# A change to a kernel

A Trainium2 kernel in raw Bass for eight cores. Each change is traced through the code before it is run; then its result is given, and at the end why.

## The reference

~~~python
import math
import jax, jax.numpy as jnp
from jax import lax
import numpy as np
D_MODEL = 1024
BATCH = 4
SEQ = 4096
DEPTH = 1
DA_HEADS = 8
DA_HEAD_DIM = D_MODEL // DA_HEADS // 2
DA_V_DIM = 2 * DA_HEAD_DIM
DA_QK_WIDTH = DA_HEADS * 2 * DA_HEAD_DIM
DA_V_WIDTH = DA_HEADS * DA_V_DIM
Q_BLOCK = 128
ML_HEADS = 4
ML_V_DIM = D_MODEL // ML_HEADS
ML_QK_DIM = ML_V_DIM // 2
ML_QK_WIDTH = ML_HEADS * ML_QK_DIM
ML_V_WIDTH = ML_HEADS * ML_V_DIM
ML_CHUNK = 64
CONV_WIDTH = 4
N_BRANCHES = 2
D_FF = 4 * D_MODEL
EPS = 1e-6
SPLIT_SIZES = (DA_QK_WIDTH, DA_QK_WIDTH, DA_V_WIDTH,
               ML_QK_WIDTH, ML_QK_WIDTH, ML_V_WIDTH, 2 * ML_HEADS, ML_V_WIDTH,
               N_BRANCHES * D_MODEL)
D_IN = int(sum(SPLIT_SIZES))
SPLIT_POINTS = [int(s) for s in np.cumsum(SPLIT_SIZES)[:-1]]
def rms_norm(x, g):
    xf = x.astype(jnp.float32)
    y = xf * lax.rsqrt(jnp.mean(xf * xf, axis=-1, keepdims=True) + EPS)
    return (y * g.astype(jnp.float32)).astype(x.dtype)
def head_rms(x):
    return x * lax.rsqrt(jnp.mean(x * x, axis=-1, keepdims=True) + EPS)
def alibi_slopes(n_heads):
    return 2.0 ** (-8.0 * jnp.arange(1, n_heads + 1, dtype=jnp.float32) / n_heads)
def causal_conv(u, w, b):
    S = u.shape[1]
    up = jnp.pad(u, ((0, 0), (CONV_WIDTH - 1, 0), (0, 0)))
    out = sum(up[:, j:j + S] * w[j] for j in range(CONV_WIDTH))
    return out + b
def diff_attention(q, k, v, lam, lam_init, norm_g):
    B, S, _ = q.shape
    f32 = jnp.float32
    q = q.astype(f32).reshape(B, S, DA_HEADS, 2, DA_HEAD_DIM).transpose(0, 2, 3, 1, 4) * (DA_HEAD_DIM ** -0.5)
    k = k.astype(f32).reshape(B, S, DA_HEADS, 2, DA_HEAD_DIM).transpose(0, 2, 3, 1, 4)
    vf = v.astype(f32).reshape(B, S, DA_HEADS, DA_V_DIM).transpose(0, 2, 1, 3)
    lamf = lam.astype(f32)
    lam_full = jnp.exp(jnp.sum(lamf[0] * lamf[1])) - jnp.exp(jnp.sum(lamf[2] * lamf[3])) + lam_init
    slopes = alibi_slopes(DA_HEADS)
    key_pos = jnp.arange(S)
    n_blocks = S // Q_BLOCK
    q_blocks = q.reshape(B, DA_HEADS, 2, n_blocks, Q_BLOCK, DA_HEAD_DIM).transpose(3, 0, 1, 2, 4, 5)
    starts = jnp.arange(n_blocks) * Q_BLOCK
    def one_block(args):
        qb, start = args
        qpos = start + jnp.arange(Q_BLOCK)
        dist = qpos[:, None] - key_pos[None, :]
        causal = dist >= 0
        bias = -slopes[:, None, None] * dist.astype(f32)
        s = jnp.einsum('bhmqd,bhmkd->bhmqk', qb, k) + bias[None, :, None]
        s = jnp.where(causal, s, -jnp.inf)
        p = jax.nn.softmax(s, axis=-1)
        a = p[:, :, 0] - lam_full * p[:, :, 1]
        return jnp.einsum('bhqk,bhkd->bhqd', a, vf)
    o = lax.map(one_block, (q_blocks, starts))
    o = o.transpose(1, 0, 3, 2, 4).reshape(B, S, DA_HEADS, DA_V_DIM)
    o = head_rms(o) * (1.0 - lam_init)
    o = o.reshape(B, S, DA_V_WIDTH) * norm_g.astype(f32)
    return o.astype(v.dtype)
def mlstm(q, k, v, i_pre, f_pre, o_pre, norm_g):
    B, S, _ = q.shape
    f32 = jnp.float32
    nc = S // ML_CHUNK
    def heads(t, d):
        return t.astype(f32).reshape(B, nc, ML_CHUNK, ML_HEADS, d).transpose(1, 0, 3, 2, 4)
    def gates(t):
        return t.astype(f32).reshape(B, nc, ML_CHUNK, ML_HEADS).transpose(1, 0, 3, 2)
    qc = heads(q, ML_QK_DIM) * (ML_QK_DIM ** -0.5)
    kc = heads(k, ML_QK_DIM)
    vc = heads(v, ML_V_DIM)
    ic = gates(i_pre)
    lfc = gates(jax.nn.log_sigmoid(f_pre.astype(f32)))
    causal = jnp.tril(jnp.ones((ML_CHUNK, ML_CHUNK), dtype=bool))
    def step(carry, xs):
        C, n, m = carry
        q_, k_, v_, ig, lf = xs
        b = jnp.cumsum(lf, axis=-1)
        g = b[..., -1]
        logd = b[..., :, None] - b[..., None, :] + ig[..., None, :]
        logd = jnp.where(causal, logd, -jnp.inf)
        inter = b + m[..., None]
        m_t = jnp.maximum(inter, jnp.max(logd, axis=-1))
        sc = jnp.einsum('bhtd,bhsd->bhts', q_, k_) * jnp.exp(logd - m_t[..., None])
        w_inter = jnp.exp(inter - m_t)
        num = w_inter[..., None] * jnp.einsum('bhtd,bhde->bhte', q_, C) + jnp.einsum('bhts,bhse->bhte', sc, v_)
        den = w_inter * jnp.einsum('bhtd,bhd->bht', q_, n) + jnp.sum(sc, axis=-1)
        h = num / jnp.maximum(jnp.abs(den), jnp.exp(-m_t))[..., None]
        log_w = g[..., None] - b + ig
        m_new = jnp.maximum(g + m, jnp.max(log_w, axis=-1))
        w_s = jnp.exp(log_w - m_new[..., None])
        decay = jnp.exp(g + m - m_new)
        C_new = decay[..., None, None] * C + jnp.einsum('bhs,bhsd,bhse->bhde', w_s, k_, v_)
        n_new = decay[..., None] * n + jnp.einsum('bhs,bhsd->bhd', w_s, k_)
        return (C_new, n_new, m_new), h
    init = (jnp.zeros((B, ML_HEADS, ML_QK_DIM, ML_V_DIM), f32),
            jnp.zeros((B, ML_HEADS, ML_QK_DIM), f32),
            jnp.zeros((B, ML_HEADS), f32))
    _, hs = lax.scan(step, init, (qc, kc, vc, ic, lfc))
    h = hs.transpose(1, 0, 3, 2, 4).reshape(B, S, ML_HEADS, ML_V_DIM)
    h = head_rms(h).reshape(B, S, ML_V_WIDTH) * norm_g.astype(f32)
    h = jax.nn.sigmoid(o_pre.astype(f32)) * h
    return h.astype(v.dtype)
def setup_inputs(seed: int = 0) -> dict:
    key = jax.random.key(seed)
    ks = jax.random.split(key, 20)
    nrm = jax.random.normal
    L = DEPTH
    f_bias = jnp.linspace(3.0, 6.0, ML_HEADS)[None, :] + 0.01 * nrm(ks[3], (L, ML_HEADS))
    i_bias = 0.1 * nrm(ks[4], (L, ML_HEADS))
    return {
        "x": nrm(ks[0], (BATCH, SEQ, D_MODEL), jnp.float32),
        "norm_mix_g": 1.0 + 0.02 * nrm(ks[1], (L, D_MODEL)),
        "w_in": nrm(ks[2], (L, D_MODEL, D_IN)) * D_MODEL ** -0.5,
        "b_gates": jnp.concatenate([i_bias, f_bias], axis=-1),
        "conv_w": nrm(ks[5], (L, CONV_WIDTH, 2 * ML_QK_WIDTH)) * CONV_WIDTH ** -0.5,
        "conv_b": 0.01 * nrm(ks[6], (L, 2 * ML_QK_WIDTH)),
        "lam": 0.1 * nrm(ks[7], (L, 4, DA_HEAD_DIM)),
        "da_norm_g": 1.0 + 0.02 * nrm(ks[8], (L, DA_V_WIDTH)),
        "ml_norm_g": 1.0 + 0.02 * nrm(ks[9], (L, ML_V_WIDTH)),
        "b_merge": 0.01 * nrm(ks[10], (L, N_BRANCHES * D_MODEL)),
        "w_branch_a": nrm(ks[11], (L, DA_V_WIDTH, D_MODEL)) * DA_V_WIDTH ** -0.5,
        "w_branch_m": nrm(ks[12], (L, ML_V_WIDTH, D_MODEL)) * ML_V_WIDTH ** -0.5,
        "w_out": nrm(ks[13], (L, D_MODEL, D_MODEL)) * D_MODEL ** -0.5,
        "norm_mlp_g": 1.0 + 0.02 * nrm(ks[14], (L, D_MODEL)),
        "w_ff1": nrm(ks[15], (L, D_MODEL, D_FF)) * D_MODEL ** -0.5,
        "w_ff2": nrm(ks[16], (L, D_FF, D_MODEL)) * D_FF ** -0.5,
        "norm_final_g": 1.0 + 0.02 * nrm(ks[17], (D_MODEL,)),
    }
def reference(x, norm_mix_g, w_in, b_gates, conv_w, conv_b, lam, da_norm_g, ml_norm_g,
              b_merge, w_branch_a, w_branch_m, w_out, norm_mlp_g, w_ff1, w_ff2, norm_final_g):
    for l in range(DEPTH):
        lam_init = 0.8 - 0.6 * math.exp(-0.3 * l)
        h = rms_norm(x, norm_mix_g[l])
        proj = h @ w_in[l]
        da_q, da_k, da_v, ml_q, ml_k, ml_v, ml_if, ml_o, mg = jnp.split(proj, SPLIT_POINTS, axis=-1)
        a_out = diff_attention(da_q, da_k, da_v, lam[l], lam_init, da_norm_g[l])
        qk = jax.nn.silu(causal_conv(jnp.concatenate([ml_q, ml_k], axis=-1), conv_w[l], conv_b[l]))
        ml_qc, ml_kc = jnp.split(qk, [ML_QK_WIDTH], axis=-1)
        if_pre = ml_if + b_gates[l]
        m_out = mlstm(ml_qc, ml_kc, ml_v, if_pre[..., :ML_HEADS], if_pre[..., ML_HEADS:], ml_o, ml_norm_g[l])
        gate = jax.nn.sigmoid(mg + b_merge[l])
        g_a, g_m = jnp.split(gate, [D_MODEL], axis=-1)
        merged = g_a * (a_out @ w_branch_a[l]) + g_m * (m_out @ w_branch_m[l])
        x = x + merged @ w_out[l]
        hm = rms_norm(x, norm_mlp_g[l])
        x = x + jnp.square(jax.nn.relu(hm @ w_ff1[l])) @ w_ff2[l]
    return rms_norm(x, norm_final_g)
~~~

## The kernel

This version passes the check below. Parts that the changes do not touch are left out, as marked.

~~~python
import math
import contextlib
import numpy as np
import concourse.bass as bass
import concourse.mybir as mybir
from concourse.bass_utils import run_bass_kernel_spmd
F32 = mybir.dt.float32
BF16 = mybir.dt.bfloat16
AF = mybir.ActivationFunctionType
ALU = mybir.AluOpType
AX = mybir.AxisListType
S = 4096
D = 1024
NT = 32
NPAIR = 16
# ... lines 16 to 23 left out
    def on(self, inst, k=1):
        inst.then_inc(self.h, k)
        self.n += k
        return self.n
class Arena:
    def __init__(self, big, base, limit):
        self.big = big
        self.off = base
        self.limit = limit
    def take(self, shape, dt):
        n = 1
        for s in shape[1:]:
            n *= s
        esz = 4 if dt == F32 else 2
        nbytes = n * esz
        off = self.off
        self.off += (nbytes + 63) // 64 * 64
        assert self.off <= self.limit, (self.off, self.limit)
        v = self.big[:, off // 2: off // 2 + nbytes // 2]
        if dt == F32:
            v = v.bitcast(F32)
        if len(shape) == 3:
            v = v.rearrange("p (a b) -> p a b", a=shape[1])
        elif len(shape) == 4:
            v = v.rearrange("p (a b c) -> p a b c", a=shape[1], b=shape[2])
        return v
PP_CW = 0
PP_CB = 32
# ... lines 52 to 69 left out
def build():
# ... lines 71 to 82 left out
    kaugd = nc.dram_tensor("kaug", [4, S], F32, kind="ExternalInput").ap()
    qaugd = nc.dram_tensor("qaug", [8, 4, S // 2], F32, kind="ExternalInput").ap()
    out = nc.dram_tensor("out", [S // 2, D], F32, kind="ExternalOutput").ap()
    with contextlib.ExitStack() as es:
        TOT = 205 * 1024
        big = es.enter_context(nc.sbuf_tensor("big", [128, TOT // 2], BF16))
# ... lines 89 to 91 left out
def emit(nc, big, psum, TOT, xl, w_in, w_a, w_m, w_o, w_1, w_2, vb, ppd, cst, mkd, kaugd, qaugd, out):
    pe, dve, act, pool, sp = nc.tensor, nc.vector, nc.scalar, nc.gpsimd, nc.sync
    def sig(name):
        return Sig(nc, name)
    def bank(i):
        return psum[:, i, :]
# ... lines 98 to 103 left out
    CA = Arena(big, 0, 12800)
# ... lines 105 to 111 left out
    small = CA.take([128, 64], F32)
    gbcA = CA.take([128, 1024], F32)
# ... lines 114 to 116 left out
    R3 = R2 + 32768
    T0 = R3 + 32768
    hT = Arena(big, R1, R2).take([128, 8, S], BF16)
    aT = Arena(big, R2, R3).take([128, 8, S // 2], BF16)
    mT = Arena(big, R3, T0).take([128, 8, S // 2], BF16)
    hT5 = hT.rearrange("p k (q e t) -> p k q e t", q=NPAIR, e=2)
    fe = pp[:, PP_FE:PP_FE + 1]
    fo = pp[:, PP_FO:PP_FO + 1]
    v_self = sig('v_self')
    a_self = sig('a_self')
# ... lines 127 to 132 left out
    TA = Arena(big, T0, TOT)
# ... lines 134 to 147 left out
        cst_sp.on(e.dma_start(out=trif, in_=cst[:, 128:256]), 16)
        cst_sp.on(e.dma_start(out=onesf, in_=cst[:, 256:384]), 16)
        cst_sp.on(e.dma_start(out=pp, in_=ppd), 16)
        cst_sp.on(e.dma_start(out=lamb, in_=vb[:, VB_LAM:VB_LAM + 256].partition_broadcast(128)), 16)
        gA_ld.on(e.dma_start(out=gbcA, in_=vb[:, VB_MIX:VB_MIX + 1024].partition_broadcast(128)), 16)
# ... lines 153 to 158 left out
        cst_id.on(e.dma_start(out=identb, in_=cst[:, 0:128]), 16)
        cst_tr.on(e.dma_start(out=trib, in_=cst[:, 128:256]), 16)
        wif_ld.on(e.dma_start(out=Wif, in_=wslice(C_IF, 8)), 16)
# ... lines 162 to 165 left out
    def norm_act(e):
        e.wait_ge(lam_d.h, 2)
        lam_e.on(e.activation(out=small[:, 3:5], in_=small[:, 0:2], func=AF.Exp))
# ... lines 169 to 171 left out
        for i in range(NT):
# ... lines 173 to 177 left out
            e.wait_ge(a_self.h, c)
            c = a_self.on(e.activation(out=sc0[:, 4 * i + 1:4 * i + 2], in_=sc0[:, 4 * i:4 * i + 1],
                                       func=AF.Ln, scale=1.0 / D, bias=EPS))
            e.wait_ge(a_self.h, c)
# ... lines 182 to 186 left out
    def norm_dve(e):
        e.wait_ge(cst_sp.h, 64)
        v_self.on(e.tensor_tensor(out=lamb[:, 0:64], in0=lamb[:, 0:64], in1=lamb[:, 64:128], op=ALU.mult))
        c = v_self.on(e.tensor_tensor(out=lamb[:, 128:192], in0=lamb[:, 128:192], in1=lamb[:, 192:256], op=ALU.mult))
        e.wait_ge(v_self.h, c)
        lam_d.on(e.tensor_reduce(out=small[:, 0:1], in_=lamb[:, 0:64], axis=AX.X, op=ALU.add))
        lam_d.on(e.tensor_reduce(out=small[:, 1:2], in_=lamb[:, 128:192], axis=AX.X, op=ALU.add))
        e.wait_ge(lam_e.h, 1)
        v_self.on(e.scalar_tensor_tensor(out=small[:, 2:3], in0=small[:, 4:5], scalar=-LAM_INIT, in1=small[:, 3:4],
                                         op0=ALU.add, op1=ALU.subtract))
# ... lines 197 to 244 left out
    TA = Arena(big, T0, TOT)
# ... lines 246 to 271 left out
    Cn = v3(TA.take([128, NT * 4], F32))
# ... lines 273 to 279 left out
    og = [TA.take([128, 256], F32) for _ in range(2)]
    hn = TA.take([128, 256], F32)
    mtok = [TA.take([128, 256], BF16) for _ in range(2)]
# ... lines 283 to 288 stand in the diff
    wv_ld = [sig('wv_ld0'), sig('wv_ld1')]
    wo_ld = [sig('wo_ld0'), sig('wo_ld1')]
    g_mm = sig('g_mm')
# ... lines 292 to 300 left out
    q_h = sig('q_h')
# ... lines 302 to 304 left out
    q_o = sig('q_o')
# ... lines 306 to 317 left out
    m_c = sig('m_c')
    m_hp = sig('m_hp')
    m_rs = sig('m_rs')
    m_t = sig('m_t')
    m_tr = sig('m_tr')
    m_o = sig('m_o')
# ... lines 324 to 326 left out
                yield h, p, h * NPAIR + p
    def n_upd(j):
        return j + 1 - (j + 1) // NPAIR
# ... lines 330 to 335 stand in the diff
    def load_qk(e, h):
        for wi, c0 in ((0, C_MQ), (1, C_MK)):
            wqk_ld[h % 2][wi].on(e.dma_start(out=Wqk[h % 2][wi], in_=wslice(c0 + h * 128, 128)), 16)
# ... lines 339 to 341 left out
    def mlstm_pool(e):
        def halo(n):
            h, wi, tb = blk(n)
            tl, up = tail[wi][tb % 2], Uh[n % 3]
# ... lines 346 to 380 left out
    def mlstm_pe(e):
# ... lines 382 to 386 left out
        def qk_mm(n):
            h, wi, tb = blk(n)
# ... lines 389 to 398 left out
        def stage_a(h, p, j):
# ... lines 400 to 412 left out
            if p % 2 == 0:
                e.wait_ge(q_o.h, 16 * h + p + 2)
# ... lines 415 to 435 left out
        def stage_b(h, p, j):
# ... lines 437 to 440 left out
            if j:
                e.wait_ge(m_hp.h, j)
            if p:
                e.wait_ge(m_c.h, n_upd(j - 1))
# ... lines 445 to 456 left out
        def stage_b2(j):
            e.wait_ge(m_t.h, j + 1)
            if j:
                e.wait_ge(m_o.h, j)
# ... lines 461 to 479 left out
    def mlstm_act(e):
        e.wait_ge(g_pre.h, 1)
        c = a_self.on(e.activation(out=tmpg, in_=pre[:, :, 4:8], func=AF.Exp, scale=-1.0))
        e.wait_ge(a_self.h, c)
        g_sp.on(e.activation(out=SPt, in_=tmpg, func=AF.Ln, bias=1.0))
# ... lines 485 to 487 left out
        g_out.on(e.activation(out=As, in_=tmpg, func=AF.Exp))
        g_out.on(e.activation(out=Ct, in_=psB, func=AF.Exp, scale=-1.0, bias=math.log(128.0 ** -0.5)))
        g_out.on(e.activation(out=Gd, in_=psG, func=AF.Exp, scale=-1.0))
        def taps(n):
            h, wi, tb = blk(n)
# ... lines 493 to 496 left out
            if n >= 3:
                e.wait_ge(q_cv.h, n - 2)
                e.wait_ge(q_o.h, n - 2)
# ... lines 500 to 503 left out
            q_t.on(e.activation(out=cacc2[n % 3][:, :, 0:ne, :], in_=ps[:, :, 0:ne, :], func=AF.Identity,
                                scale=pp[:, PP_CW + cc * 4 + 3:PP_CW + cc * 4 + 4], bias=pp[:, PP_CB + cc:PP_CB + cc + 1]))
        def exp_qk(n):
# ... lines 507 to 514 left out
            e.wait_ge(a_self.h, c)
            q_sg.on(e.activation(out=sg_, in_=sg_, func=AF.Exp, scale=-1.0))
        def stage_a(h, p, j):
# ... lines 518 to 522 left out
            for jj in range(2):
                i = 2 * p + jj
                m_va.on(e.activation(out=Va[s][:, jj, 0:256], in_=bank(0)[:, jj * 256:(jj + 1) * 256], func=AF.Copy,
                                     scale=As[:, i, h:h + 1]))
            e.wait_ge(m_og.h, j + 1)
            if j >= 2:
                e.wait_ge(m_t.h, j - 1)
# ... lines 530 to 532 left out
            e.wait_ge(a_self.h, c)
            m_os.on(e.activation(out=og[s], in_=og[s], func=AF.Exp, scale=-1.0))
        def stage_b(h, p, j):
# ... lines 536 to 541 left out
            e.wait_ge(m_hp.h, j + 1)
            c = a_self.on(e.activation(out=junkm, in_=hpre[p % 2], func=AF.Square, accum_out=s_[:, 4:5]))
            e.wait_ge(a_self.h, c)
            c = a_self.on(e.activation(out=s_[:, 5:6], in_=s_[:, 4:5], func=AF.Ln, scale=1.0 / 256, bias=EPS))
            e.wait_ge(a_self.h, c)
            m_rs.on(e.activation(out=s_[:, 6:7], in_=s_[:, 5:6], func=AF.Exp, scale=-0.5))
        def stage_b2(j):
            h, p = j // NPAIR, j % NPAIR
            e.wait_ge(m_tr.h, j + 1)
# ... lines 551 to 570 left out
    def mlstm_dve(e):
        e.wait_ge(g_mm.h, NT)
        e.wait_ge(bg_ld.h, 16)
        g_pre.on(e.tensor_tensor(out=pre, in0=bank(6)[:, 0:256].rearrange("p (i g) -> p i g", g=8),
                                 in1=bg.unsqueeze(1).broadcast_to([128, NT, 8]), op=ALU.add))
        e.wait_ge(g_sp.h, 1)
        g_spd.on(e.tensor_scalar(out=v4(SPp_f)[:, :, 0, :], in0=v4(SPt_f)[:, :, 1, :], scalar1=fe, scalar2=None, op0=ALU.mult))
        g_spd.on(e.tensor_scalar(out=v4(SPp_f)[:, :, 1, :], in0=v4(SPt_f)[:, :, 0, :], scalar1=fo, scalar2=None, op0=ALU.mult))
        g_spd.on(e.tensor_tensor(out=SPs, in0=v4(SPt_f)[:, :, 0, :], in1=v4(SPt_f)[:, :, 1, :], op=ALU.add))
# ... lines 580 to 582 left out
        g_tg.on(e.tensor_tensor(out=tmpg, in0=pre[:, :, 0:4], in1=psB, op=ALU.add))
        def conv_qk(n):
            h, wi, tb = blk(n)
            cc = h if wi == 0 else 4 + h
            e.wait_ge(q_t.h, n + 1)
            e.wait_ge(q_h.h, n + 1)
            ub = Uh[n % 3].rearrange("p q e t -> p (q e) t") if wi else Uh[n % 3][:, :, 0, :]
            ca = cacc2[n % 3].rearrange("p q e t -> p (q e) t") if wi else cacc2[n % 3][:, :, 0, :]
            for t in (2, 1, 0):
                ins = e.scalar_tensor_tensor(out=ca, in0=ub[:, :, t:t + 128], scalar=pp[:, PP_CW + cc * 4 + t:PP_CW + cc * 4 + t + 1],
                                             in1=ca, op0=ALU.mult, op1=ALU.add)
                if t:
                    c = v_self.on(ins)
                    e.wait_ge(v_self.h, c)
                else:
                    q_cv.on(ins)
        def silu_qk(n):
            h, wi, tb = blk(n)
# ... lines 601 to 621 left out
        def stage_b(h, p, j):
            if p < NPAIR - 1:
                e.wait_ge(m_u.h, n_upd(j))
                if n_upd(j) > 1:
                    e.wait_ge(m_c.h, n_upd(j) - 1)
# ... lines 627 to 636 left out
            e.wait_ge(v_self.h, c)
            c = v_self.on(e.scalar_tensor_tensor(out=s_[:, 1:2], in0=bank(4)[:, 256:257], scalar=Cn[:, 2 * p, h:h + 1], in1=s_[:, 0:1],
                                                 op0=ALU.mult, op1=ALU.max))
            e.wait_ge(v_self.h, c)
            c = v_self.on(e.reciprocal(out=s_[:, 2:3], in_=s_[:, 1:2]))
            e.wait_ge(v_self.h, c)
            c = v_self.on(e.tensor_tensor(out=s_[:, 3:4], in0=s_[:, 2:3], in1=c_t, op=ALU.mult))
            e.wait_ge(v_self.h, c)
            if j >= 2:
                e.wait_ge(m_rs.h, j - 1)
            m_hp.on(e.tensor_scalar(out=hpre[p % 2], in0=bank(4)[:, 0:256], scalar1=s_[:, 3:4], scalar2=None, op0=ALU.mult))
        def stage_c(h, p, j):
            s_ = scm[p % 2]
            e.wait_ge(m_os.h, j + 1)
            e.wait_ge(m_hp.h, j + 1)
            e.wait_ge(m_rs.h, j + 1)
# ... lines 653 to 656 left out
            e.wait_ge(v_self.h, c)
            if j >= 2:
                e.wait_ge(m_tr.h, j - 1)
# ... lines 660 to 665 left out
        c = v_self.on(e.tensor_scalar(out=Cn, in0=Ct, scalar1=-1.0, scalar2=None, op0=ALU.mult))
        e.wait_ge(v_self.h, c)
        order = list(pairs())
        stage_a(*order[0])
        for h, p, j in order:
# ... lines 671 to 673 left out
            if j + LEAD - 1 < 64:
                conv_qk(j + LEAD - 1)
            stage_c(h, p, j)
# ... lines 677 to 687 stand in the diff
    rec = TA.take([128, 2, 4], F32)
    ssq = TA.take([128, 4], F32)
    lnq = TA.take([128, 4], F32)
    rsq = TA.take([128, 4], F32)
    assert TA.off <= W0
    TA = Arena(big, W0, TOT)
    Wd0 = [TA.take([128, 8, 128], BF16) for _ in range(4)]
    Wd1 = [TA.take([128, 8, 128], BF16) for _ in range(3)]
    osb = TA.take([128, 2, 4, 129], F32)
    of0 = TA.take([128, 4, 128], F32)
# ... lines 698 to 708 stand in the diff
    t_e = sig('t_e')
    t_av = sig('t_av')
    t_o = sig('t_o')
    t_sq = sig('t_sq')
    t_rs = sig('t_rs')
    t_ab = sig('t_ab')
# ... lines 715 to 726 stand in the diff
    def load_wm(e, dc):
        srcs = (wslice(C_MG + dc * 128, 128), wslice(C_MG + 1024 + dc * 128, 128), wsq(w_a, dc * 128, 128), wsq(w_m, dc * 128, 128))
        for j in range(4):
# ... lines 730 to 764 stand in the diff
                               start=True, stop=(r < 0))
                if r >= 0:
                    ins = e.matmul(bank(bk)[:, c0:c0 + 128], lhsT=identb, rhs=maskb[:, r % 2, :], start=False, stop=True)
                if r < 0:
                    t_s.on(ins)
                elif a:
                    t_s.on(ins, 2)
        def omm(h, m, i):
            T = 80 * h + 4 * m * (m + 1) + i
            r = i - 8 * m
            u0 = r // 2 if r >= 0 else 0
            if i == 0 and (h or m):
                e.wait_ge(t_o.h, 3 * (4 * h + m))
            if r >= 0:
                e.wait_ge(t_e.h, 2 * T + 2)
            for a in range(2):
# ... lines 781 to 848 stand in the diff
            e.wait_ge(t_sq.h, hm + 1)
            return a_self.on(e.activation(out=lnq, in_=ssq, func=AF.Ln, scale=1.0 / 128, bias=EPS))
        def rms_exp(hm, c):
            e.wait_ge(a_self.h, c)
            if hm:
                e.wait_ge(t_ab.h, 4 * hm)
            t_rs.on(e.activation(out=rsq, in_=lnq, func=AF.Exp, scale=-0.5))
        for h in range(8):
            for m in range(4):
                for i in range(8 * m + 8):
                    T = 80 * h + 4 * m * (m + 1) + i
                    c0 = (i - 8 * m) // 2 * 128 if i >= 8 * m else 0
                    if T >= 3:
                        e.wait_ge(t_av.h, T - 2)
                    if i >= 8 * m:
                        e.wait_ge(t_s.h, 2 * T + 2)
                        t_e.on(e.activation(out=Pb[T % 3][:, :, c0:512], in_=psum[:, 2 * (i % 2):2 * (i % 2) + 2, c0:512], func=AF.Exp,
                                            scale=0.125), 2)
                    else:
# ... lines 868 to 937 stand in the diff
    assert TA.off <= W0
    TA = Arena(big, T0 + 32768, W0)
    sg = [TA.take([128, 512], F32) for _ in range(2)]
    t1 = TA.take([128, 512], F32)
    t2 = TA.take([128, 512], F32)
    TA = Arena(big, W0 + 8192, TOT)
    Wm = [Wd0, [TA.take([128, 8, 128], BF16) for _ in range(4)]]
    Wout = [Arena(big, W0 + 16384 * s, TOT).take([128, 8, 512], BF16) for s in range(2)]
# ... lines 946 to 950 left out
    def merge_pool(e):
        wout_ld[1].on(e.dma_start(out=Wout[1], in_=wsq(w_o, 512, 512)), 16)
        for dc in range(8):
# ... lines 954 to 960 left out
            for m in range(4):
                it = 4 * dc + m
                e.wait_ge(c_t.h, 2 * it + 2)
                c_mg.on(e.tensor_tensor(out=mgT[:, dc, m * 512:(m + 1) * 512], in0=t1, in1=t2, op=ALU.add))
    def merge_pe(e):
        for dc in range(8):
            for m in range(4):
                it = 4 * dc + m
                b0 = 4 * (it % 2)
# ... lines 970 to 975 stand in the diff
                        else:
                            e.wait_ge(c_t.h, 2 * (it - 2) + j - 1)
                    for kc in range(8):
                        if j < 2:
                            rhs = hT5[:, kc, 4 * m:4 * m + 4, 0, :]
                        elif j == 2:
                            rhs = aT[:, kc, m * 512:(m + 1) * 512]
                        else:
                            rhs = mT[:, kc, m * 512:(m + 1) * 512]
                        ins = e.matmul(bank(b0 + j), lhsT=Wm[dc % 2][j][:, kc, :], rhs=rhs, start=(kc == 0), stop=(kc == 7))
                    c_mm.on(ins)
    def merge_act(e):
        for it in range(32):
            dc = it // 4
            for j in range(2):
                e.wait_ge(c_mm.h, 4 * it + j + 1)
                if it >= 1:
                    e.wait_ge(c_t.h, 2 * (it - 1) + j + 1)
                c_sg.on(e.activation(out=sg[j], in_=bank(4 * (it % 2) + j), func=AF.Sigmoid,
                                     bias=pp[:, PP_BM + 8 * j + dc:PP_BM + 8 * j + dc + 1]))
    def merge_dve(e):
        for it in range(32):
            for j, tt in ((0, t1), (1, t2)):
                e.wait_ge(c_mm.h, 4 * it + 2 + j + 1)
                e.wait_ge(c_sg.h, 2 * it + j + 1)
                if it >= 1:
                    e.wait_ge(c_mg.h, it)
                c_t.on(e.tensor_tensor(out=tt, in0=bank(4 * (it % 2) + 2 + j), in1=sg[j], op=ALU.mult))
    TA = Arena(big, T0 + 32768, W0)
    xin2 = [TA.take([128, 1024], F32) for _ in range(2)]
    TA = Arena(big, W0 + 8192, W0 + 16384)
# ... lines 1007 to 1022 left out
        gA_ld.on(e.dma_start(out=gbcA, in_=vb[:, VB_MLP:VB_MLP + 1024].partition_broadcast(128)), 16)
        gB_ld.on(e.dma_start(out=gbcB, in_=vb[:, VB_FIN:VB_FIN + 1024].partition_broadcast(128)), 16)
# ... lines 1025 to 1031 left out
    def outp_pe(e):
# ... lines 1033 to 1042 left out
        def proj(t, half):
            if t == 0:
                e.wait_ge(wout_ld[half].h, 16)
            if t >= 2:
                e.wait_ge(o_x1.h, 2 * (t - 2) + half + 1)
# ... lines 1048 to 1057 left out
    def outp_act(e):
# ... lines 1059 to 1062 left out
        for t in range(NPAIR):
            e.wait_ge(o_x1.h, 2 * t + 2)
            c = a_self.on(e.activation(out=junk4, in_=x1[:, t, :], func=AF.Square, accum_out=scw[:, 4 * t:4 * t + 1]))
            e.wait_ge(a_self.h, c)
            c = a_self.on(e.activation(out=scw[:, 4 * t + 1:4 * t + 2], in_=scw[:, 4 * t:4 * t + 1], func=AF.Ln, scale=1.0 / D, bias=EPS))
            e.wait_ge(a_self.h, c)
# ... lines 1069 to 1072 left out
    def outp_dve(e):
# ... lines 1074 to 1077 left out
        def add(t):
            e.wait_ge(x2_ld[t % 2].h, 16 * (t // 2 + 1))
            for half in range(2):
                e.wait_ge(o_mm[half].h, t + 1)
# ... lines 1082 to 1097 left out
    TA = Arena(big, W0 + 16384, TOT)
    Wf = [Arena(big, o, TOT).take([128, 8, 1024], BF16) for o in (R3, R3 + 16384, W0)]
    outt = [TA.take([128, 1024], F32) for _ in range(2)]
    TA = Arena(big, T0 + 32768, W0)
# ... lines 1102 to 1144 left out
    def mlp_pe(e):
        for g in range(4):
# ... lines 1147 to 1159 left out
            for j in range(32):
                t, half = j // 2, j % 2
# ... lines 1162 to 1168 left out
    def mlp_act(e):
# ... lines 1170 to 1176 left out
        for t in range(NPAIR):
            e.wait_ge(f_x.h, 96 + 2 * t + 2)
            c = a_self.on(e.activation(out=junk5, in_=x1[:, t, :], func=AF.Square, accum_out=scf[:, 4 * t:4 * t + 1]))
            e.wait_ge(a_self.h, c)
            c = a_self.on(e.activation(out=scf[:, 4 * t + 1:4 * t + 2], in_=scf[:, 4 * t:4 * t + 1], func=AF.Ln, scale=1.0 / D, bias=EPS))
            e.wait_ge(a_self.h, c)
            f_rs.on(e.activation(out=scf[:, 4 * t + 2:4 * t + 3], in_=scf[:, 4 * t + 1:4 * t + 2], func=AF.Exp, scale=-0.5))
    def mlp_dve(e):
        for g in range(4):
            for j in range(32):
                t, half = j // 2, j % 2
# ... lines 1188 to 1193 left out
                if g == 3 and half == 1:
# ... lines 1195 to 1200 left out
                    f_o.on(e.scalar_tensor_tensor(out=outt[t % 2], in0=x1[:, t, :], scalar=scf[:, 4 * t + 2:4 * t + 3], in1=gbcB,
                                                  op0=ALU.mult, op1=ALU.mult))
    def phase_end(sigs):
        for s in sigs:
            sp.wait_ge(s.h, s.n)
        bar.n += 1
        sp.sem_inc(bar.h, 1)
    def enter(e):
        e.wait_ge(bar.h, bar.n)
    norm_sp(sp), norm_pool(pool), norm_act(act), norm_dve(dve), norm_pe(pe)
    phase_end([n_cpv, n_cpa, n_hb, n_tr, n_rs, v_self, a_self, cst_sp, cst_id, cst_tr])
# ... lines 1212 to 1218 stand in the diff
    phase_end([t_at, t_ab, t_e, t_av, t_tr, v_self, a_self])
    for e in (pe, dve, act, pool):
        enter(e)
    merge_pool(pool), merge_act(act), merge_dve(dve), merge_pe(pe)
    phase_end([c_mg, c_t, c_sg, c_mm])
# ... lines 1224 to 1226 left out
    phase_end([o_cpv, o_cpa, o_hm, o_tr, o_rs, o_x1, a_self, x2_ld[0], x2_ld[1], gA_ld, gB_ld])
# ... lines 1228 to 1276 left out
def _make_aug(c):
# ... lines 1278 to 1282 left out
    for h in range(8):
        sl = 2.0 ** -(h + 1)
# ... lines 1285 to 1324 left out
~~~

## The check

Each version is built for the chip and then run in the instruction-level simulator with its race detector on. The run must end, and the outputs must be finite and agree with the reference within bounds. A version can fail by a data race, a semaphore race, a deadlock, NaN or inf, wrong values, a read of memory that it has not written, or a refusal by the build. The simulator fills memory that was never written with NaN and refuses most reads of bytes that still belong to an earlier tile.

## Change 1, to the kernel above

~~~diff
--- before.py
+++ after.py
@@ -283,6 +283,9 @@
     junkm = TA.take([128, 256], BF16)
     scm = [TA.take([128, 16], F32) for _ in range(2)]
     assert TA.off <= W0
+    mts = nc.dram_tensor("mts", [128, 8, S // 2], BF16, kind="Internal").ap()
+    mt_st = sig('mt_st')
+    mt_ld = sig('mt_ld')
     wif_ld = sig('wif_ld')
     bg_ld = sig('bg_ld')
     wqk_ld = [[sig('wqk_ld%d%d' % (s, w)) for w in range(2)] for s in range(2)]
@@ -330,6 +333,11 @@
     def mlstm_sp(e):
         bg_ld.on(e.dma_start(out=bg, in_=vb[:, VB_BG:VB_BG + 8].partition_broadcast(128)), 16)
         gB_ld.on(e.dma_start(out=gbcB, in_=vb[:, VB_MLG:VB_MLG + 1024].partition_broadcast(128)), 16)
+        for h in range(4):
+            for half in range(2):
+                e.wait_ge(m_o.h, 16 * h + 8 * half + 8)
+                sl = (slice(None), slice(2 * h, 2 * h + 2), slice(1024 * half, 1024 * half + 1024))
+                mt_st.on(e.dma_start(out=mts[sl], in_=mT[sl]), 16)
     LEAD = 6
     def blk(n):
         return n // 16, n % 2, n // 2 % 8
@@ -677,11 +685,12 @@
             if j + LEAD - 2 < 64:
                 silu_qk(j + LEAD - 2)
     TA = Arena(big, T0, TOT)
-    KTa = TA.take([128, S], BF16)
-    KTb = TA.take([128, S], BF16)
-    Vg = TA.take([128, NT, 130], BF16)
-    QTa = TA.take([128, S // 2], BF16)
-    QTb = TA.take([128, S // 2], BF16)
+    SA = Arena(big, R3, T0 + 128)
+    TA = Arena(big, T0 + 128, TOT)
+    def head_set(ar):
+        return (ar.take([128, S], BF16), ar.take([128, S], BF16), ar.take([128, S // 2], BF16), ar.take([128, S // 2], BF16),
+                ar.take([128, NT, 130], BF16))
+    sets = [head_set(SA), head_set(TA)]
     Pb = [TA.take([128, 2, 512], BF16) for _ in range(3)]
     maskb = TA.take([128, 2, 128], BF16)
     abf = TA.take([128, 4, 128], BF16)
@@ -698,11 +707,11 @@
     of1 = TA.take([128, 4, 128], F32)
     Wd = [Wd0, Wd1]
     wm_ld = [[sig('wm_ld%d%d' % (s, j)) for j in range(4)] for s in range(2)]
+    t_z0 = sig('t_z0')
+    t_z1 = sig('t_z1')
     mask_ld = sig('mask_ld')
-    kaug_ld = sig('kaug_ld')
-    qaug_ld = sig('qaug_ld')
+    aug_ld = [sig('aug_ld0'), sig('aug_ld1')]
     wd_ld = [[sig('wd_ld%d%d' % (s, j)) for j in range(3)] for s in range(2)]
-    t_set = sig('t_set')
     t_pj = sig('t_pj')
     t_kv = sig('t_kv')
     t_s = sig('t_s')
@@ -715,12 +724,37 @@
     t_tr = sig('t_tr')
     t_at = sig('t_at')
     PB = [7, 0, 1, 2, 3]
+    POST = {4: -1, 7: 0, 12: 1, 20: 2}
+    GROUP = {}
+    for k in range(24):
+        if k not in POST:
+            GROUP[k] = len(GROUP)
+    CLOSE = {7: 0, 23: 1, 47: 2, 79: 3}
+    def bank7_free(e, h, k):
+        if k < 0:
+            return
+        if k in POST:
+            if 4 * h + POST[k] >= 0:
+                e.wait_ge(t_at.h, 4 * h + POST[k] + 1)
+            else:
+                bank7_free(e, h, k - 1)
+        elif h < 7:
+            g = GROUP[k]
+            e.wait_ge(t_kv.h, 32 * (h + 1) + (2 * g + 2 if g < 12 else 12 + g + 1))
+    def zero_rows(e, z, s):
+        KTa, KTb, QTa, QTb, Vg = s
+        for rows in (KTa[64:128, :], KTb[0:64, :], QTa[64:128, :], QTb[0:64, :]):
+            c = z.on(e.memset(rows.bitcast(F32), 0.0))
+            e.wait_ge(z.h, c)
+        z.on(e.memset(Vg[:, :, 128:129], 1.0))
     def oreg(a, u):
         if u < 3:
             return bank(4 + a)[:, u * 129:(u + 1) * 129]
         return bank(6)[:, a * 129:(a + 1) * 129]
     def attn_sp(e):
         gA_ld.on(e.dma_start(out=gbcA, in_=vb[:, VB_DAG:VB_DAG + 1024].partition_broadcast(128)), 16)
+        e.wait_ge(t_av.h, 80 * 7)
+        mt_ld.on(e.dma_start(out=mT, in_=mts), 16)
     def load_wd(e, h):
         for j, c0 in enumerate((C_Q, C_K, C_V)):
             wd_ld[h % 2][j].on(e.dma_start(out=Wd[h % 2][j], in_=wslice(c0 + h * 128, 128)), 16)
@@ -730,35 +764,39 @@
             wm_ld[dc % 2][j].on(e.dma_start(out=Wm[dc % 2][j], in_=srcs[j]), 16)
     def attn_pool(e):
         mask_ld.on(e.dma_start(out=maskb, in_=mkd.rearrange("p (r q) -> p r q", r=8)[:, 0:2, 0:128]), 16)
-        e.wait_ge(t_set.h, 4)
-        kaug_ld.on(e.dma_start(out=KTa[64:68, :], in_=kaugd), 16)
-        kaug_ld.on(e.dma_start(out=KTb[0:4, :], in_=kaugd), 16)
-        for h in range(8):
-            if h + 1 < 8:
-                if h >= 1:
-                    e.wait_ge(t_pj.h, 20 * h)
-                load_wd(e, h + 1)
-            if h >= 1:
-                e.wait_ge(t_s.h, 160 * h)
-            qaug_ld.on(e.dma_start(out=QTa[64:68, :], in_=qaugd[h]), 16)
-            qaug_ld.on(e.dma_start(out=QTb[0:4, :], in_=qaugd[h]), 16)
+        def load_aug(h):
+            KTa, KTb, QTa, QTb, Vg = sets[h % 2]
+            if h < 2:
+                aug_ld[h % 2].on(e.dma_start(out=KTa[64:68, :], in_=kaugd), 16)
+                aug_ld[h % 2].on(e.dma_start(out=KTb[0:4, :], in_=kaugd), 16)
+            aug_ld[h % 2].on(e.dma_start(out=QTa[64:68, :], in_=qaugd[h]), 16)
+            aug_ld[h % 2].on(e.dma_start(out=QTb[0:4, :], in_=qaugd[h]), 16)
+        load_wd(e, 1)
+        e.wait_ge(t_z0.h, 4)
+        load_aug(0)
+        zero_rows(e, t_z1, sets[1])
+        e.wait_ge(t_z1.h, 5)
+        load_aug(1)
+        for h in range(1, 7):
+            e.wait_ge(t_pj.h, 20 * h)
+            load_wd(e, h + 1)
+            e.wait_ge(t_s.h, 160 * h)
+            load_aug(h + 1)
         e.wait_ge(t_pj.h, 140)
         load_wm(e, 0)
     def attn_pe(e):
         def post2(hm):
             e.wait_ge(t_ab.h, 4 * hm + 4)
-            if hm % 4 == 3 and hm < 31:
-                e.wait_ge(t_kv.h, 32 * (hm // 4 + 1) + 12)
-            elif hm:
-                e.wait_ge(t_at.h, hm)
             for u in range(4):
                 ins = e.transpose(out=bankb(7)[:, u * 128:(u + 1) * 128], in_=abf[:, u, :], identity=identb)
             t_tr.on(ins)
         def smm(h, m, i):
             r = i - 8 * m
             c0 = r // 2 * 128 if r >= 0 else 0
-            if m == 0 and i < 2:
-                e.wait_ge(t_kv.h, 32 * h + 30 + 2 * i)
+            if m == 0 and i == 0:
+                e.wait_ge(t_kv.h, 32 * (h + 1))
+                e.wait_ge(aug_ld[h % 2].h, 64 + 32 * (h // 2))
+            KTa, KTb, QTa, QTb, Vg = sets[h % 2]
             for a, KTx, QTx in ((0, KTa, QTa), (1, KTb, QTb)):
                 bk = 2 * (i % 2) + a
                 ins = e.matmul(bank(bk)[:, c0:512], lhsT=KTx[:, i * 128:(i + 1) * 128], rhs=QTx[:, m * 512 + c0:(m + 1) * 512],
@@ -781,68 +819,71 @@
                 if r < 0:
                     e.wait_ge(t_e.h, 2 * T + a + 1)
                 for u in range(u0, 4):
-                    ins = e.matmul(oreg(a, u), lhsT=Pb[T % 3][:, a, u * 128:(u + 1) * 128], rhs=Vg[:, i, 0:129],
+                    ins = e.matmul(oreg(a, u), lhsT=Pb[T % 3][:, a, u * 128:(u + 1) * 128], rhs=sets[h % 2][4][:, i, 0:129],
                                    start=(i == 0 and (u == 0 or (u == 3 and a == 0))), stop=(i == 8 * m + 2 * u + 1),
                                    skip_group_check=True)
             t_av.on(ins)
+        def group(h, g, q):
+            w = Wd[h % 2]
+            if g < 12:
+                for kc in range(4 * q, 4 * q + 4):
+                    rhs = hT[:, kc, g * 512:(g + 1) * 512] if g < 8 else hT5[:, kc, 4 * (g - 8):4 * (g - 8) + 4, 0, :]
+                    ins = e.matmul(bank(7), lhsT=w[1 if g < 8 else 0][:, kc, :], rhs=rhs, start=(kc == 0), stop=(kc == 7))
+            else:
+                for jj in (2 * q, 2 * q + 1):
+                    i = 4 * (g - 12) + jj
+                    for kc in range(8):
+                        ins = e.matmul(bank(7)[:, jj * 128:(jj + 1) * 128], lhsT=hT[:, kc, i * 128:(i + 1) * 128],
+                                       rhs=w[2][:, kc, :], start=(kc == 0), stop=(kc == 7))
+            if q:
+                t_pj.on(ins)
+        def slot(h, n):
+            k, ph = n // 3, n % 3
+            if k in POST and ph == 0 and 4 * h + POST[k] >= 0:
+                bank7_free(e, h, k - 1)
+                post2(4 * h + POST[k])
+            if k in GROUP and ph < 2 and h < 7:
+                g = GROUP[k]
+                if ph == 0:
+                    bank7_free(e, h, k - 1)
+                    if g in (0, 8, 12):
+                        e.wait_ge(wd_ld[(h + 1) % 2][{0: 1, 8: 0, 12: 2}[g]].h, 16 * ((h + 1) // 2 + 1))
+                group(h + 1, g, ph)
+        e.wait_ge(wd_ld[0][1].h, 16)
+        for tb in range(8):
+            if tb >= 5:
+                e.wait_ge(t_kv.h, 2 * (tb - 5) + 2)
+            for kc in range(8):
+                ins = e.matmul(bank(PB[tb % 5]), lhsT=Wd[0][1][:, kc, :], rhs=hT[:, kc, tb * 512:(tb + 1) * 512],
+                               start=(kc == 0), stop=(kc == 7))
+            t_pj.on(ins)
+        e.wait_ge(wd_ld[0][0].h, 16)
+        for m in range(4):
+            e.wait_ge(t_kv.h, 2 * (m + 3) + 2)
+            for kc in range(8):
+                ins = e.matmul(bank(PB[(m + 3) % 5]), lhsT=Wd[0][0][:, kc, :], rhs=hT5[:, kc, 4 * m:4 * m + 4, 0, :],
+                               start=(kc == 0), stop=(kc == 7))
+            t_pj.on(ins)
+        e.wait_ge(wd_ld[0][2].h, 16)
+        for i4 in range(8):
+            e.wait_ge(t_kv.h, 16 + 2 * i4 if i4 < 5 else 20 + i4)
+            for jj in range(4):
+                i = 4 * i4 + jj
+                for kc in range(8):
+                    ins = e.matmul(bank(PB[(i4 + 2) % 5])[:, jj * 128:(jj + 1) * 128], lhsT=hT[:, kc, i * 128:(i + 1) * 128],
+                                   rhs=Wd[0][2][:, kc, :], start=(kc == 0), stop=(kc == 7))
+            t_pj.on(ins)
+        e.wait_ge(mask_ld.h, 16)
+        tiles = [(m, i) for m in range(4) for i in range(8 * m + 8)]
+        smm(0, 0, 0)
         for h in range(8):
-            sl = h % 2
-            e.wait_ge(wd_ld[sl][1].h, 16 * (h // 2 + 1))
-            for tb in range(8):
-                bk = PB[tb % 5]
-                if tb >= 5:
-                    e.wait_ge(t_kv.h, 32 * h + 2 * (tb - 5) + 2)
-                elif tb == 0 and h:
-                    e.wait_ge(t_at.h, 4 * h - 1)
-                elif tb == 1 and h:
-                    e.wait_ge(t_e.h, 160 * h)
-                for kc in range(8):
-                    ins = e.matmul(bank(bk), lhsT=Wd[sl][1][:, kc, :], rhs=hT[:, kc, tb * 512:(tb + 1) * 512],
-                                   start=(kc == 0), stop=(kc == 7))
-                t_pj.on(ins)
-            if h:
-                post2(4 * h - 1)
-            e.wait_ge(wd_ld[sl][0].h, 16 * (h // 2 + 1))
-            for m in range(4):
-                bk = PB[(m + 3) % 5]
-                if bk == 7:
-                    if h:
-                        e.wait_ge(t_at.h, 4 * h)
-                    else:
-                        e.wait_ge(t_kv.h, 12)
-                else:
-                    e.wait_ge(t_kv.h, 32 * h + 2 * (m + 3) + 2)
-                for kc in range(8):
-                    ins = e.matmul(bank(bk), lhsT=Wd[sl][0][:, kc, :], rhs=hT5[:, kc, 4 * m:4 * m + 4, 0, :],
-                                   start=(kc == 0), stop=(kc == 7))
-                t_pj.on(ins)
-            e.wait_ge(wd_ld[sl][2].h, 16 * (h // 2 + 1))
-            for i4 in range(8):
-                bk = PB[(i4 + 2) % 5]
-                if i4 == 0:
-                    e.wait_ge(t_kv.h, 32 * h + 16)
-                elif i4 < 5:
-                    e.wait_ge(t_kv.h, 32 * h + 16 + 2 * (i4 - 1) + 2)
-                else:
-                    e.wait_ge(t_kv.h, 32 * h + 24 + i4 - 4)
-                for jj in range(4):
-                    i = 4 * i4 + jj
-                    for kc in range(8):
-                        ins = e.matmul(bank(bk)[:, jj * 128:(jj + 1) * 128], lhsT=hT[:, kc, i * 128:(i + 1) * 128],
-                                       rhs=Wd[sl][2][:, kc, :], start=(kc == 0), stop=(kc == 7))
-                t_pj.on(ins)
-            if h == 0:
-                e.wait_ge(mask_ld.h, 16)
-                e.wait_ge(kaug_ld.h, 32)
-            e.wait_ge(qaug_ld.h, 32 * (h + 1))
-            tiles = [(m, i) for m in range(4) for i in range(8 * m + 8)]
-            smm(h, 0, 0)
             for n, (m, i) in enumerate(tiles):
                 if n + 1 < len(tiles):
                     smm(h, *tiles[n + 1])
+                elif h < 7:
+                    smm(h + 1, 0, 0)
+                slot(h, n)
                 omm(h, m, i)
-                if i == 10 and m:
-                    post2(4 * h + m - 1)
         post2(31)
     def attn_act(e):
         def rms_ln(hm):
@@ -868,70 +909,77 @@
                         for a in range(2):
                             e.wait_ge(t_s.h, 2 * T + a + 1)
                             t_e.on(e.activation(out=Pb[T % 3][:, a, :], in_=bank(2 * (i % 2) + a), func=AF.Exp, scale=0.125))
-                    if m and i == 6:
-                        c = rms_ln(4 * h + m - 1)
-                    if m and i == 7:
-                        rms_exp(4 * h + m - 1, c)
-            rms_exp(4 * h + 3, rms_ln(4 * h + 3))
+                    hm = 4 * h + m - 1
+                    if hm >= 0 and i == 4:
+                        c = rms_ln(hm)
+                    if hm >= 0 and i == 5:
+                        rms_exp(hm, c)
+        rms_exp(31, rms_ln(31))
     def attn_dve(e):
         e.wait_ge(gA_ld.h, 32)
         c = v_self.on(e.tensor_scalar(out=gbcA, in0=gbcA, scalar1=1.0 - LAM_INIT, scalar2=None, op0=ALU.mult))
-        v_self.on(e.memset(Vg[:, :, 128:129], 1.0))
-        t_set.on(e.memset(KTa[64:128, :], 0.0))
-        t_set.on(e.memset(KTb[0:64, :], 0.0))
-        t_set.on(e.memset(QTa[64:128, :], 0.0))
-        t_set.on(e.memset(QTb[0:64, :], 0.0))
+        zero_rows(e, t_z0, sets[0])
         e.wait_ge(v_self.h, c)
         def post2(hm):
             h, m = hm // 4, hm % 4
             e.wait_ge(t_tr.h, hm + 1)
             t_at.on(e.tensor_copy(out=aT[:, h, m * 512:(m + 1) * 512], in_=bankb(7)[:, 0:512]))
+        def kv_copy(h, g, bk):
+            KTa, KTb, QTa, QTb, Vg = sets[h % 2]
+            e.wait_ge(t_pj.h, 20 * h + g + 1)
+            if g < 12:
+                da, db = (KTa, KTb) if g < 8 else (QTa, QTb)
+                cols = slice((g % 8) * 512, (g % 8 + 1) * 512)
+                t_kv.on(e.tensor_copy(out=da[0:64, cols], in_=bank(bk)[0:64, :]))
+                t_kv.on(e.tensor_copy(out=db[64:128, cols], in_=bank(bk)[64:128, :]))
+            else:
+                i4 = g - 12
+                t_kv.on(e.tensor_copy(out=Vg[:, 4 * i4:4 * i4 + 4, 0:128], in_=bank(bk).rearrange("p (j d) -> p j d", j=4)))
+        def close(h, m):
+            hm = 4 * h + m
+            e.wait_ge(t_av.h, 80 * h + 4 * (m + 1) * (m + 2))
+            t_o.on(e.tensor_copy(out=osb[:, 0, 0:3, :], in_=bank(4)[:, 0:387].rearrange("p (u d) -> p u d", u=3)))
+            t_o.on(e.tensor_copy(out=osb[:, 1, 0:3, :], in_=bank(5)[:, 0:387].rearrange("p (u d) -> p u d", u=3)))
+            c = t_o.on(e.tensor_copy(out=osb[:, :, 3, :], in_=bank(6)[:, 0:258].rearrange("p (a d) -> p a d", a=2)))
+            e.wait_ge(t_o.h, c)
+            c = v_self.on(e.reciprocal(out=rec, in_=osb[:, :, :, 128]))
+            e.wait_ge(v_self.h, c)
+            c = v_self.on(e.tensor_scalar(out=rec[:, 1, :], in0=rec[:, 1, :], scalar1=small[:, 2:3], scalar2=None, op0=ALU.mult))
+            v_self.on(e.tensor_tensor(out=of0, in0=osb[:, 0, :, 0:128], in1=rec[:, 0, :].unsqueeze(2).broadcast_to([128, 4, 128]),
+                                      op=ALU.mult))
+            e.wait_ge(v_self.h, c)
+            c = v_self.on(e.tensor_tensor(out=of1, in0=osb[:, 1, :, 0:128], in1=rec[:, 1, :].unsqueeze(2).broadcast_to([128, 4, 128]),
+                                          op=ALU.mult))
+            e.wait_ge(v_self.h, c)
+            c = v_self.on(e.tensor_tensor(out=of0, in0=of0, in1=of1, op=ALU.add))
+            e.wait_ge(v_self.h, c)
+            c = v_self.on(e.tensor_tensor(out=of1, in0=of0, in1=of0, op=ALU.mult))
+            e.wait_ge(v_self.h, c)
+            t_sq.on(e.tensor_reduce(out=ssq, in_=of1, axis=AX.X, op=ALU.add))
+        def scale(hm):
+            h = hm // 4
+            e.wait_ge(t_rs.h, hm + 1)
+            if hm:
+                e.wait_ge(t_tr.h, hm)
+            for u in range(4):
+                t_ab.on(e.scalar_tensor_tensor(out=abf[:, u, :], in0=of0[:, u, :], scalar=rsq[:, u:u + 1],
+                                               in1=gbcA[:, h * 128:(h + 1) * 128], op0=ALU.mult, op1=ALU.mult))
+        for g in range(20):
+            kv_copy(0, g, PB[g % 5] if g < 8 else PB[(g - 5) % 5] if g < 12 else PB[(g - 10) % 5])
         for h in range(8):
-            for tb in range(8):
-                bk = PB[tb % 5]
-                e.wait_ge(t_pj.h, 20 * h + tb + 1)
-                t_kv.on(e.tensor_copy(out=KTa[0:64, tb * 512:(tb + 1) * 512], in_=bank(bk)[0:64, :]))
-                t_kv.on(e.tensor_copy(out=KTb[64:128, tb * 512:(tb + 1) * 512], in_=bank(bk)[64:128, :]))
-            if h:
-                post2(4 * h - 1)
-            for m in range(4):
-                bk = PB[(m + 3) % 5]
-                e.wait_ge(t_pj.h, 20 * h + 8 + m + 1)
-                t_kv.on(e.tensor_copy(out=QTa[0:64, m * 512:(m + 1) * 512], in_=bank(bk)[0:64, :]))
-                t_kv.on(e.tensor_copy(out=QTb[64:128, m * 512:(m + 1) * 512], in_=bank(bk)[64:128, :]))
-            for i4 in range(8):
-                bk = PB[(i4 + 2) % 5]
-                e.wait_ge(t_pj.h, 20 * h + 12 + i4 + 1)
-                t_kv.on(e.tensor_copy(out=Vg[:, 4 * i4:4 * i4 + 4, 0:128], in_=bank(bk).rearrange("p (j d) -> p j d", j=4)))
-            for m in range(4):
-                hm = 4 * h + m
-                if m:
-                    post2(hm - 1)
-                e.wait_ge(t_av.h, 80 * h + 4 * (m + 1) * (m + 2))
-                t_o.on(e.tensor_copy(out=osb[:, 0, 0:3, :], in_=bank(4)[:, 0:387].rearrange("p (u d) -> p u d", u=3)))
-                t_o.on(e.tensor_copy(out=osb[:, 1, 0:3, :], in_=bank(5)[:, 0:387].rearrange("p (u d) -> p u d", u=3)))
-                c = t_o.on(e.tensor_copy(out=osb[:, :, 3, :], in_=bank(6)[:, 0:258].rearrange("p (a d) -> p a d", a=2)))
-                e.wait_ge(t_o.h, c)
-                c = v_self.on(e.reciprocal(out=rec, in_=osb[:, :, :, 128]))
-                e.wait_ge(v_self.h, c)
-                c = v_self.on(e.tensor_scalar(out=rec[:, 1, :], in0=rec[:, 1, :], scalar1=small[:, 2:3], scalar2=None, op0=ALU.mult))
-                v_self.on(e.tensor_tensor(out=of0, in0=osb[:, 0, :, 0:128], in1=rec[:, 0, :].unsqueeze(2).broadcast_to([128, 4, 128]),
-                                          op=ALU.mult))
-                e.wait_ge(v_self.h, c)
-                c = v_self.on(e.tensor_tensor(out=of1, in0=osb[:, 1, :, 0:128], in1=rec[:, 1, :].unsqueeze(2).broadcast_to([128, 4, 128]),
-                                              op=ALU.mult))
-                e.wait_ge(v_self.h, c)
-                c = v_self.on(e.tensor_tensor(out=of0, in0=of0, in1=of1, op=ALU.add))
-                e.wait_ge(v_self.h, c)
-                c = v_self.on(e.tensor_tensor(out=of1, in0=of0, in1=of0, op=ALU.mult))
-                e.wait_ge(v_self.h, c)
-                t_sq.on(e.tensor_reduce(out=ssq, in_=of1, axis=AX.X, op=ALU.add))
-                e.wait_ge(t_rs.h, hm + 1)
-                if hm:
-                    e.wait_ge(t_tr.h, hm)
-                for u in range(4):
-                    t_ab.on(e.scalar_tensor_tensor(out=abf[:, u, :], in0=of0[:, u, :], scalar=rsq[:, u:u + 1],
-                                                   in1=gbcA[:, h * 128:(h + 1) * 128], op0=ALU.mult, op1=ALU.mult))
+            for n in range(80):
+                k, ph = n // 3, n % 3
+                if n in (7, 16, 32, 56):
+                    hm = 4 * h + {7: -1, 16: 0, 32: 1, 56: 2}[n]
+                    if hm >= 0:
+                        scale(hm)
+                if k in POST and ph == 0 and 4 * h + POST[k] >= 0:
+                    post2(4 * h + POST[k])
+                if k in GROUP and ph == 1 and h < 7:
+                    kv_copy(h + 1, GROUP[k], 7)
+                if n in CLOSE:
+                    close(h, CLOSE[n])
+        scale(31)
         post2(31)
     TA = Arena(big, T0, TOT)
     mgT = TA.take([128, 8, S // 2], BF16)
@@ -970,6 +1018,8 @@
                 for j in range(4):
                     if m == 0:
                         e.wait_ge(wm_ld[dc % 2][j].h, 16 * (dc // 2 + 1))
+                    if it == 0 and j == 3:
+                        e.wait_ge(mt_ld.h, 16)
                     if it >= 2:
                         if j < 2:
                             e.wait_ge(c_sg.h, 2 * (it - 2) + j + 1)
@@ -1212,7 +1262,7 @@
     for e in (pe, dve, act, pool):
         enter(e)
     mlstm_sp(sp), mlstm_pool(pool), mlstm_act(act), mlstm_dve(dve), mlstm_pe(pe)
-    phase_end([m_o, m_t, m_rs, m_c, q_o, v_self, a_self, m_tr, m_hp, q_h])
+    phase_end([m_o, m_t, m_rs, m_c, q_o, v_self, a_self, m_tr, m_hp, q_h, mt_st])
     for e in (pe, dve, act, pool):
         enter(e)
     attn_sp(sp), attn_pool(pool), attn_act(act), attn_dve(dve), attn_pe(pe)
~~~

### Trace

1. The hunks, in order.
 - mLSTM declarations: DRAM tensor `mts`, semaphores `mt_st` and `mt_ld`.
 - `mlstm_sp`: eight stores of `mT` slices, gated by `m_o`.
 - Arenas: `SA` over R3..T0+128, `TA` from T0+128, two operand `sets`.
 - Semaphores: `t_z0`, `t_z1`, `aug_ld[2]` replace `t_set`, `kaug_ld`, `qaug_ld`.
 - Helpers `POST`, `GROUP`, `CLOSE`, `bank7_free`, `zero_rows`; `attn_sp` reloads `mT`.
 - `attn_pool`: augmentation rows per set, set 1 zeroed on Pool.
 - `attn_pe`: the next head's projections go through bank 7 inside the current head; `post2` loses its own bank wait.
 - `attn_act`: ln/exp moved to i = 4 and 5, across heads too.
 - `attn_dve`: split into `kv_copy`, `close`, `scale`, `post2` by tile number.
 - `merge_pe` waits `mt_ld`; `phase_end` of mLSTM adds `mt_st`.

2. Space. A set is 8192+8192+4096+4096+8320 = 32896 bytes; `SA` has 32768+128 = 32896, an exact fit. `TA`: 128+32896, `Pb` 6144, `maskb` 512, `abf` 1024, and `rec`, `ssq`, `lnq`, `rsq` at 64 each give 40960 past T0. The limit W0 is defined in a left-out line, but the merge arena T0+32768..W0 holds `sg`, `t1`, `t2` of 4x2048 = 8192, so W0 is at least T0+40960 in the passing code. `assert TA.off <= W0` holds with equality allowed. Set 0's last 128 bytes end where set 1 starts.

3. Is `mT` saved completely before set 0 overwrites it? The store for h=0, half=0 waits `m_o` 8, half=1 waits 16, and the last waits 16*3+8+8 = 64. `stage_b2` on PE waits `m_o` >= j, so one increment per pair fits; a pair gives 128 columns of a 2048-column row, and eight pairs give 1024. The lines that write `mT` are left out. The eight stores cover all eight rows and both halves, and `phase_end` waits `mt_st` at 128 before attention enters. The Trainium skill's DMA page says only the full count shows that data landed, and the full total is what SP waits for.

4. Is the reload early? `e.wait_ge(t_av.h, 80 * 7)` is met after all tiles of heads 0 to 6. Head 7 uses `sets[1]`, and `kv_copy` and `load_aug` stop at head 7, so the last set-0 user is head 6. Its score matmuls precede its last `omm`. Merge reads `mT` only for j == 3, and the first such read waits `mt_ld` 16. Closed.

5. Initialization. `zero_rows` clears KTa/QTa rows 64..127, KTb/QTb rows 0..63, and sets Vg column 128. The fp32 bitcast halves the even widths 4096 and 2048, and both Pool and Vector may write SBUF. Pool waits `t_z0` 4 before augmenting set 0, and `t_z1` 5 for set 1. Could PE read set 0's Vg ones early? The memset precedes all `kv_copy` operations on the FIFO Vector queue, and PE waits `t_kv` 32. Set 1's ones reach PE through `t_z1`, Pool and `aug_ld[1]` 64. The Pool memset of column 128 and Vector copies to columns 0..127 touch different bytes.

6. `aug_ld` counts: set 0 gets 64 for head 0, then 32 for heads 2, 4, 6; set 1 likewise. The wait `64 + 32 * (h // 2)` gives 64, 64, 96, 96, ..., 160, 160. `load_aug(h+1)` comes after `t_s` 160h, which follows PE's wait for head h-1 on that semaphore and all its score reads. No increment can stand in for another load.

7. Head 0 projections rotate over five banks with index g. Head 0's `kv_copy` picks `PB[g%5]`, `PB[(g-5)%5]`, `PB[(g-10)%5]`, all equal to g mod 5. The waits: tb=5 needs copy 0, `t_kv` 2; m=0 (g=8) needs copy 3, value 8; i4=4 (g=16) needs copy 11, value 24; i4=5 needs copy 12, value 25. All match two increments below g=12 and one from there on. The total is 32, awaited by `smm(0, 0, 0)`.

8. Bank 7 afterwards. 24 slots minus four POST slots leave 20 groups. At k=0 `bank7_free` returns without a wait: is the prior head's group 19 still being copied? `smm(h+1, 0, 0)` has already waited `t_kv` 32*(h+2), which covers it. Middle: k=5 calls `bank7_free(4)`, waiting `t_at` 4h after `post2(4h-1)`; for h=0 it recurses to g=3, value 40. g=16 gives 32(h+1)+29, correct.

9. In head 7 `bank7_free(6)` waits for nothing before `post2(28)`. Can those transposes overwrite bank 7 while Vector copies `post2(27)`? PE waits `t_ab` 116, signaled by `scale(28)` at n=16, and Vector's `post2(27)` stands at n=12. The skill's PSUM page calls the Vector queue strict FIFO. Likewise 29 (n=32 after 21), 30 (n=56 after 36), and 31 after 60. The copy is ordered.

10. Deadlock through one head. PE slot 12 needs `scale(4h-1)` at Vector n=7, which needs ACT's exp at tile 5, whose score was issued at PE n=4. Vector n=7 copies group 2 after PE finishes it in slot 7, then `close(h,0)` waits for `omm(7)`; PE's `omm(8)` waits that `t_o`. ACT tile 12 needs `t_sq` from that close. Slot 21 needs `scale` at n=16, hence ACT tile 13. Slot 36 needs n=32, hence tile 29 and close 23. Slot 60 needs n=56, hence tile 53 and close 47. The last group's copy at n=70 precedes `smm(h+1,0,0)` in PE n=79. Every edge goes to earlier work.

11. Shared scratch. `scale(hm)` always comes before `close(hm+1)` on Vector (n=7 scale first, 16 before 23, 32 before 47, 56 before 79), so `of0` and `ssq` survive. `rms_exp` waits `t_ab` 4hm before rewriting `rsq`; `scale` waits `t_tr` hm before rewriting `abf`.

12. Score banks across heads: `smm(h+1,0,0)` writes banks 0 and 1, last used by tile 78, whose exp was awaited by `omm(78)`. Tile 1 of the new head follows `omm(79)`. Pb stays guarded by `t_av` T-2.

13. Sets and weights. `kv_copy(h+1)` writes the set read by head h-1; its `t_pj` comes from a matmul issued after all of that head's matmuls, and the TensorE page says matmuls complete in program order. `load_wd(h+1)` waits `t_pj` 20h, when head h-1's use of that slot has ended; `load_wm` waits 140, after head 6's use of `Wd0`. Splitting a bank-7 accumulation over two slots is harmless, since the matmuls in between write banks 0 to 6 only.

14. No fault remains. The riskiest new access is the head-7 transpose into bank 7 without a `t_at` wait; `post2`'s `e.wait_ge(t_ab.h, 4 * hm + 4)` with Vector order closes it. The remaining doubt is the exact arena fit and the left-out `mT` writer. The forecast is a pass.

Verdict before the run: it passes the check (chance of passing: 85 in 100).

### Result

The version passed the check.

## Why change 1 passed

A near version gave wrong values:

~~~text
output 0 (4, 4096, 1024): relative error 2.642e-01 (under 2e-2 is asked for); farthest at (3, 3074, 110): -0.3621236979961395 for 4.004872798919678
~~~

From that version to this one:

~~~diff
--- before.py
+++ after.py
@@ -911,7 +911,7 @@
                             t_e.on(e.activation(out=Pb[T % 3][:, a, :], in_=bank(2 * (i % 2) + a), func=AF.Exp, scale=0.125))
                     hm = 4 * h + m - 1
-                    if hm >= 0 and i == 6:
+                    if hm >= 0 and i == 4:
                         c = rms_ln(hm)
-                    if hm >= 0 and i == 7:
+                    if hm >= 0 and i == 5:
                         rms_exp(hm, c)
         rms_exp(31, rms_ln(31))
@@ -970,6 +970,6 @@
             for n in range(80):
                 k, ph = n // 3, n % 3
-                if n in (8, 16, 32, 56):
-                    hm = 4 * h + {8: -1, 16: 0, 32: 1, 56: 2}[n]
+                if n in (7, 16, 32, 56):
+                    hm = 4 * h + {7: -1, 16: 0, 32: 1, 56: 2}[n]
                     if hm >= 0:
                         scale(hm)
~~~

The easiest place to break is the scratch `of0`. `close(h, 0)` overwrites it and stands at n = 7 (`CLOSE = {7: 0, ...}`), while `scale(4h-1)` still has to read the previous head's m = 3 block from it. In the passing version `if n in (7, 16, 32, 56):` stands above `if n in CLOSE:` in the same loop body. So at n = 7 Vector issues `scale(4h-1)` first, and only then `close(h, 0)`.

The near version had scale at n = 8. At n = 7 `close(h, 0)` replaced `of0`, then `scale(4h-1)` multiplied the new block by `rsq` of the old one. The data went into the m = 3 columns of `aT` for heads 0 to 6. Head 7 was spared, because `scale(31)` follows the loop with no later close. Each core takes alternate 128-token tiles, so m = 3 is pairs 12 to 15, tokens 3072 to 4095. The message's farthest element, token 3074, lies there. A fully ordered overwrite is no race, hence finite wrong values.

The Act hunk, from i = 6 and 7 to i = 4 and 5, makes `rsq` ready earlier. No cycle shows with Vector's move alone; not run. The ordering rule comes from the code.

On a chip. No chip run of this version is shown, and a pass in the simulator leaves that open.

The trace in hindsight. The forecast was right. Step 11 decided it: "n=7 scale first, 16 before 23, 32 before 47, 56 before 79" is exactly the order whose loss at n = 8 the near version shows. Step 10's edges recount correctly: tiles 5, 13, 29 and 53 supply the four scales. Step 14 ranked the head-7 transpose into bank 7 as riskiest, though the exposed place was `of0`.

The result settles step 2's exact arena fit against `W0` and, for the simulator, step 3's reliance on the left-out lines that write `mT`.

To carry over. When a software-pipelining change moves a consumer of single-buffered scratch to a later iteration, list its slot against the next producer's slot on the same engine, including statement order within one iteration. An overwrite that is fully ordered by waits gives wrong values, with no race to report.
